# A change to a kernel

A Trainium2 kernel in raw Bass. Each change is traced through the code before it is run; then its result is given, and at the end why.

## The inputs

From the reference program:

~~~python
D_MODEL = 1024
BATCH = 1
SEQ = 1024
DEPTH = 1
DEC_BATCH = 8
DEC_SEQ = 1
PAST_LEN = 8192
PAGE_SIZE = 128
MLA_HEADS = 8
MLA_NOPE = 64
MLA_ROPE = 32
MLA_VDIM = 64
Q_LORA = 384
KV_LORA = 256
HG_HEADS = 4
HG_DK = 128
HG_DV = 128
HG_CHUNK = 32
MLA_WIDTH = MLA_HEADS * MLA_VDIM
HG_QK = HG_HEADS * HG_DK
HG_WIDTH = HG_HEADS * HG_DV
MIX_WIDTH = MLA_WIDTH + HG_WIDTH
OFF_CKV = Q_LORA
OFF_KR = OFF_CKV + KV_LORA
OFF_HG = OFF_KR + MLA_ROPE
IN_COLS = OFF_HG + 2 * HG_QK + 2 * HG_WIDTH
MEM_TOKENS = 256
MEM_HEADS = 4
MEM_HDIM = 128
D_FF = 2816
CONV_W = 3
Q_BLOCK = 128
ROPE_BASE = 10000.0
EPS = 1e-6
kernel_name = 'hybrid_mla_hgrn2_decode_step'
~~~

The reference program's inputs, by name, type and shape:

~~~text
x_prompt: float32 [1, 1024, 1024]
x_sample: float32 [8, 1, 1024]
mem_prompt: float32 [1, 256, 1024]
cache_ckv: float32 [1, 640, 128, 256]
cache_krope: float32 [1, 640, 128, 32]
page_table: int32 [8, 64]
cache_mem_k: float32 [1, 8, 256, 4, 128]
cache_mem_v: float32 [1, 8, 256, 4, 128]
state_hgrn: float32 [1, 8, 4, 128, 128]
state_conv: float32 [1, 8, 2, 2816]
norm_mix: float32 [1, 1024]
w_in: float32 [1, 1024, 2720]
norm_q: float32 [1, 384]
norm_kv: float32 [1, 256]
w_uq: float32 [1, 384, 8, 96]
w_uk: float32 [1, 256, 8, 64]
w_uv: float32 [1, 256, 8, 64]
hg_lb_raw: float32 [2, 512]
norm_hg: float32 [1, 128]
w_out: float32 [1, 1024, 1024]
norm_memx: float32 [1, 1024]
norm_mem: float32 [1, 1024]
w_mq: float32 [1, 1024, 4, 128]
w_mk: float32 [1, 1024, 4, 128]
w_mv: float32 [1, 1024, 4, 128]
w_mo: float32 [1, 4, 128, 1024]
norm_ffn: float32 [1, 1024]
w_up: float32 [1, 1024, 5632]
conv_w: float32 [1, 3, 2816]
conv_b: float32 [1, 2816]
w_down: float32 [1, 2816, 1024]
norm_final: float32 [1024]
~~~

## The kernel

This version passes the check below. Parts that the changes do not touch are left out, as marked.

~~~python
from contextlib import ExitStack
import numpy as np
import concourse.bass as bass
from concourse import mybir
ALU = mybir.AluOpType
ACT = mybir.ActivationFunctionType
AX = mybir.AxisListType.X
F32 = mybir.dt.float32
F32R = mybir.dt.float32r
I32 = mybir.dt.int32
U32 = mybir.dt.uint32
P = 128
D = 1024
KD = D // P
T = 1024
NT = T // P
NS = 8
TT = T + NS
# ... lines 19 to 27 left out
HG = 4
# ... lines 29 to 38 left out
NF = FF // P
# ... lines 40 to 49 left out
FPARTS = [range(0, 5), range(5, 10), range(10, 14), range(14, 18), range(18, 22)]
FSLOTS = 6
# ... lines 52 to 54 left out
def build_program(nc, i, o):
    ctx = ExitStack()
    with ctx:
# ... lines 58 to 66 left out
        def place(start, end, *items):
            out = []
            for name, shape, dt in items:
                out.append(at(name, shape, dt, start))
                start += (size(shape) + 31) // 32 * 32
            assert start <= end, (items[-1][0], start - end)
            return out
        ident = keep("ident", [P, P])
# ... lines 75 to 86 left out
        small = keep("small", [P, 128])
        idx = keep("idx", [P, GT], I32)
        XT0 = top[0]
        XT = keep("XT", [P, KD, TT])
        W0 = top[0]
# ... lines 92 to 97 left out
        SQ = keep("SQ", [P, TT])
# ... lines 99 to 101 left out
        XH = keep("XH", [P, KD, TT], F32R)
        XL = keep("XL", [P, KD, TT], F32R)
        A1 = B0 = top[0]
        B1 = 229344
        PS = ctx.enter_context(nc.psum_tensor("PS", [P, 8, 512], F32))
        xstage = place(B0, B1, *[(f"xstage{n}", [P, D], F32) for n in range(NT + 1)])
# ... lines 108 to 118 stand in the diff
            B0 + HG * TT * 4, B1, ("cqr", [P, KQ, TT], F32), ("ckvT", [P, KV, TT], F32), ("trig", [P, TT], F32),
            ("cqh", [P, KQ, TT], F32R), ("cql", [P, KQ, TT], F32R))
        R1 = B0 + HG * TT * 4
        Q0 = R1 + KQ * TT * 4
        ckh, ckl0 = place(R1, Q0, ("ckh", [P, KV, TT], F32R), ("ckl0", [P, TT], F32R))
        Pr = place(R1, Q0, *[(f"Pr{n}", [P, T], F32) for n in range(2)])
        PT0, = place(R1 + KV * TT * 4, Q0, ("PT0", [P, NT, P], F32))
        MO, V, PT1 = place(Q0, B1, ("MO", [P, 4, TT], F32), ("V", [P, NT, 512], F32), ("PT1", [P, NT, P], F32))
        V1 = Q0 + 4 * TT * 4
        kro, ckvos = place(V1 + 16384, B1, ("kro", [P, NT + 1, ROPE], F32), ("ckvos", [NS, KVL], F32))
        ckvo, = place(S0, S0 + 2 * 4128, ("ckvo", [P, NT, KVL], F32))
        PTr = [PT0, PT1]
        qT, kT = place(A0, A1, ("qT", [P, H, TT], F32), ("kT", [P, H, TT], F32))
# ... lines 132 to 138 left out
        rc0, rk0, KRT0, KPT0 = place(W0, S0, *page(0), ("KRT0", [P, 512], F32), ("KPT0", [P, 1024], F32))
        rc1, rk1, KRT1, KPT1, KPT2, qlatR, qlat, qr = place(
            XT0, W0, *page(1), ("KRT1", [P, 512], F32), *[(f"KPT{n}", [P, 1024], F32) for n in (1, 2)],
            ("qlatR", [P, 2 * KV * 2, NS, H], F32), ("qlat", [P, KV, NS, H], F32), ("qr", [P, NS, H], F32))
        Oacc, sel32, rc2, rk2, rc3, rk3, KPT3, KPT4 = place(
            A0, A1, ("Oacc", [P, NS, KVL + 4], F32), ("sel32", [P, 32], F32), *page(2), *page(3), *[(f"KPT{n}", [P, 1024], F32) for n in (3, 4)])
        pieces, rk4 = place(R1, Q0, ("pieces", [P, 4, 512], F32), ("rk4", [P, GP, ROPE], F32))
        rc4, Og = place(V1, B1, ("rc4", [P, GP, KVL], F32), ("Og", [P, NG, KVL], F32))
        rc, rk = [rc0, rc1, rc2, rc3, rc4], [rk0, rk1, rk2, rk3, rk4]
        KPT, KRT = [KPT0, KPT1, KPT2, KPT3, KPT4], [KRT0, KRT1]
        wukT = at("wukT", [P, H, KVL], F32, XT0 + (GP * (KVL + ROPE) + 512) * 4)
        Ps = place(S0, S0 + 4128, *[(f"Ps{n}", [P, 512], F32) for n in range(2)])
# ... lines 151 to 188 left out
        def sem(name):
            return ctx.enter_context(nc.semaphore(name))
        psum_full = {"d": sem("dense_full"), "r": sem("rec_full")}
        freed = {n: sem(f"freed_{n}") for n in ("v", "s", "ms", "rv", "rs")}
# ... lines 193 to 201 left out
        sb_in, sb_out, hst_out = sem("sb_in"), sem("sb_out"), sem("hst_out")
# ... lines 203 to 205 left out
        b_new, b_exp, b_nexp, chain_new = [sem(n) for n in ("b_new", "b_exp", "b_nexp", "chain_new")]
        gate_new, g_exp, g_den, g_rec, qk_new = [sem(n) for n in ("gate_new", "g_exp", "g_den", "g_rec", "qk_new")]
        o_sq, o_ms, o_rstd = sem("o_sq"), sem("o_ms"), sem("o_rstd")
# ... lines 209 to 212 left out
        xt_out, xt_back = sem("xt_out"), sem("xt_back")
# ... lines 214 to 230 left out
        uses, nth, last_of = {}, {"d": 0, "r": 0, "v": 0, "s": 0, "ms": 0, "rv": 0, "rs": 0}, {}
# ... lines 232 to 240 left out
        def use_dense(key, by="v"):
# ... lines 242 to 248 left out
        def full(eng, key):
            eng.wait_ge(psum_full[uses[key][5]], uses[key][0])
        def emptied(eng, key):
            eng.wait_ge(freed[uses[key][2]], uses[key][3])
        def bank(key, n=0):
            return PS[:, uses[key][1][n], :]
        def chunks(key, lo=0, hi=P, n=CH):
# ... lines 256 to 322 left out
        def weights(j):
            name, k = jobs[j][0], jobs[j][1]
            if in_last(name):
# ... lines 326 to 328 left out
                home, part = (ring_place[job_no[("a", NF - 1)]] + (c - 4) // 2) % 2, slice(512 * (c % 2), 512 * (c % 2) + 512)
# ... lines 330 to 343 left out
        rec_bank = [0]
        def use_rec(key, by):
            rec_bank[0] ^= 1
            use(key, [6 + rec_bank[0]], by)
        def plan_recurrence(h):
            use_rec(("tk", h, 0), "rs"), use_rec(("tk", h, 1), "rs")
# ... lines 350 to 363 stand in the diff
            use_rec(("sot", h), "rv")
        for h in range(HG):
            for name in ("f", "g", "q", "i"):
                use_dense((name, h))
                if (name, h) == ("f", 0):
# ... lines 369 to 499 left out
        def load_weight(sp, j):
# ... lines 501 to 504 left out
            for c0, src in jobs[j][2]:
                m = src.shape[-1]
                sp.dma_start(wtile(wraw, j, jobs[j][1])[:, :, c0:c0 + m], src).then_inc(w_in_sem[j % 2], 16)
# ... lines 508 to 529 left out
        def _(sp):
            sp.dma_start(ident[:, :], i["ident"]).then_inc(ident_in, 16)
# ... lines 532 to 539 left out
            sp.dma_start(kept, XT[:, :, :].rearrange("p k t -> p (k t)")).then_inc(xt_out, 16)
            sp.dma_start(o["conv_sample"][0, :, 0], i["state_conv"][0, :, 1]).then_inc(cs_out, 16)
            for j in range(2, len(jobs)):
                load_weight(sp, j)
                if j == job_no[("out", 1)]:
                    full(sp, ("go", GT - 1))
                    sp.wait_ge(xt_out, 16)
                    sp.dma_start(XT[:, :, :].rearrange("p k t -> p (k t)"), kept).then_inc(xt_back, 16)
                if j % 4 == 2 and 4 < j <= 4 * HG + 2:
# ... lines 549 to 552 left out
                    sp.dma_start(SB[:, :, :], i["state_hgrn"][0, :, h].rearrange("b k v -> k b v")).then_inc(sb_in, 16)
# ... lines 554 to 595 left out
        def sequence_values(eng, step, b):
# ... lines 597 to 600 left out
            eng.tensor_tensor(Oacc[:, b, 0:KVL], Og[:, 0, :], Og[:, 1, :], ALU.add).then_inc(seq_o, 1)
        @block.gpsimd
        def _(gp):
            steps = [0]
            def step(ins):
                steps[0] += 1
                ins.then_inc(pstep, 1)
                gp.wait_ge(pstep, steps[0])
# ... lines 609 to 622 left out
            def load_pages(g):
                if g == 0:
                    emptied(gp, "idx")
                    gp.wait_ge(xt_out, 16)
# ... lines 627 to 641 left out
            gp.memset(small[:, 0:32], 1.0).then_inc(ones_set, 1)
# ... lines 643 to 655 left out
        def _(pe):
            def begin(key):
                for by, n in uses[key][4]:
                    pe.wait_ge(freed[by], n)
            def end(ins, stream="d"):
                ins.then_inc(psum_full[stream], 1)
# ... lines 662 to 694 left out
            def turn(key, tiles):
                begin(key)
                at_ = 0
                for tile in tiles:
                    w = tile.shape[0]
                    ins = pe.transpose(bank(key)[0:tile.shape[1], at_:at_ + w], tile, ident[0:w, 0:w])
                    at_ += w
                end(ins, uses[key][5])
# ... lines 703 to 717 left out
            def hg_turn_keys(h, half):
                pe.wait_ge(qk_new, h + 1)
                turn(("tk", h, half), [t2[:, (4 * half + n) * P:(4 * half + n + 1) * P] for n in range(4)])
            def hg_turn_values(h, half):
                emptied(pe, ("i", h))
                turn(("tv", h, half), [v0[:, (4 * half + n) * P:(4 * half + n + 1) * P] for n in range(4)])
            def hg_scores(h, half):
                key = ("a", h, half)
                begin(key)
                for n in range(4):
# ... lines 728 to 755 stand in the diff
                emptied(pe, ("o", h, half))
                turn(("ot", h, half), [AT[:, half, n, :] for n in range(4)])
            def hg_sample_turn(h):
# ... lines 759 to 776 stand in the diff
            def recurrence(h, slot):
                if slot in (0, 1):
                    hg_turn_keys(h, slot)
                elif slot == 2:
                    hg_scores(h, 0)
                elif slot in (3, 4):
# ... lines 783 to 811 stand in the diff
                    dense((name, h), XH, XL, mix_ready, then=lambda t: recurrence(h - 1, 8 * n + t) if h
                          else sample_sums("mix") if (name, t) == ("g", 0) else None)
                    if (name, h) == ("f", 0):
                        prompt_sums("mix")
            for n, name in enumerate((("cq", 0), ("cq", 1), ("cq", 2), ("ckv", 0))):
                dense(name, XH, XL, mix_ready, then=lambda t: recurrence(HG - 1, 8 * n + t))
# ... lines 818 to 829 left out
            for n in range(NT):
                key = ("v", n)
                begin(key)
                for c in range(KV):
                    ins = pe.matmul(bank(key), ckvT[:, c, n * P:n * P + P], wuv[:, c, :], start=(c == 0), stop=(c == KV - 1))
                end(ins)
                if n < 4:
                    turn(("ckvo", 2 * n), [ckvT[:, c, m * P:m * P + P] for m in (2 * n, 2 * n + 1) for c in range(KV)])
                elif n == 4:
                    begin("kro")
                    for m in range(NT):
                        ins = pe.transpose(bank("kro")[:, m * ROPE:m * ROPE + ROPE], trig[96:P, m * P:m * P + P], ident[96:P, 96:P])
                    end(ins)
# ... lines 843 to 877 left out
            def latent_queries(n):
                if n == 8:
                    pe.wait_ge(wuk_in, 16)
                    pe.wait_ge(xt_out, 16)
# ... lines 882 to 913 left out
            def part_scores(g):
# ... lines 915 to 917 left out
                for r in range(4):
                    q4 = slice(32 * r, 32 * r + 32)
                    pe.matmul(PS[0:H, r, :], qr[q4, b, :], kr[q4, :], start=True, stop=False, skip_group_check=True,
                              tile_position=(32 * r, 0))
# ... lines 922 to 1111 left out
            def end_part(cc, c, part):
# ... lines 1113 to 1117 left out
                for f in part:
                    t, slot, first, final = f - FPARTS[last][0], f % FSLOTS, f == FPARTS[last][0], f == NF - 1
# ... lines 1120 to 1155 left out
        def _(act):
            steps = [0]
            def step(ins):
                steps[0] += 1
                ins.then_inc(sstep, 1)
                act.wait_ge(sstep, steps[0])
            def rstd_rows(key, out, width):
# ... lines 1163 to 1170 left out
                act.activation(out, out, ACT.Exp, scale=-0.5).then_inc(freed["s"], 1)
            def rstd_columns(stage, out, width, between=lambda: None):
# ... lines 1173 to 1175 left out
                act.activation(SS[:, 0:T], PS[:, b:b + 2, :].rearrange("p b n -> p (b n)"), ACT.Identity, bias=eps[:, 0:1], scale=1.0 / width).then_inc(freed["s"], 1)
# ... lines 1177 to 1179 left out
                act.activation(SS[:, T:TT], bank(key)[:, 0:NS], ACT.Identity, bias=eps[:, 0:1], scale=1.0 / width).then_inc(freed["s"], 1)
# ... lines 1181 to 1186 left out
            def split_and_square(stage, gain, src, hi, ready, n):
                for k in range(n):
                    ready(k)
                    act.activation(hi[:, k, :], src[:, k, :], ACT.Copy, scale=gains[:, gain + k:gain + k + 1]).then_inc(hi_done, 1)
                    if k:
                        if k > 1:
                            act.wait_ge(ss_done, ss_before[stage] + k - 1)
                        act.activation(SQ[:, 0:src.shape[2]], src[:, k, :], ACT.Square).then_inc(sq_done, 1)
# ... lines 1195 to 1198 left out
            def x_out(n):
# ... lines 1200 to 1202 left out
                act.activation(XT[:, 0:4, n * P:n * P + w], bank(key)[:, 0:4 * w].rearrange("p (k t) -> p k t", k=4),
                               ACT.Copy).then_inc(freed["s"], 1)
# ... lines 1205 to 1222 left out
            for k in range(KD):
# ... lines 1224 to 1228 left out
                act.activation(XH[:, k, :], XT[:, k, :], ACT.Copy, scale=gains[:, k:k + 1]).then_inc(hi_done, 1)
# ... lines 1230 to 1234 left out
            step(act.activation(small[:, 0:rows], small[:, 0:rows], ACT.Identity, bias=eps[:, 0:1], scale=1.0 / D))
            step(act.activation(small[:, 16:16 + rows], small[:, 0:rows], ACT.Ln))
            act.activation(small[:, 16:16 + rows], small[:, 16:16 + rows], ACT.Exp, scale=-0.5).then_inc(rstd_raw, 1)
# ... lines 1238 to 1240 left out
            b = uses["stat_mix"][1][0]
            act.activation(RB1[:, 0:T], PS[:, b:b + 2, :].rearrange("p b n -> p (b n)"), ACT.Copy).then_inc(freed["s"], 1)
            full(act, ("stat_mix", "samples"))
            act.activation(RB1[:, T:TT], bank("stat_mix")[:, 0:NS], ACT.Copy).then_inc(freed["s"], 1)
            def turned_out(h, name, half, dst):
                key = (name, h, half)
                full(act, key)
                act.activation(dst[:, 4 * half:4 * half + 4, :].rearrange("p n v -> p (n v)"), bank(key), ACT.Copy).then_inc(freed["rs"], 1)
# ... lines 1249 to 1257 stand in the diff
                act.wait_ge(o_ms, 2 * h + half + 1)
# ... lines 1259 to 1268 stand in the diff
                act.wait_ge(ready, n)
                step(act.activation(out, den, ACT.Ln))
                act.activation(out, out, ACT.Exp, scale=-1.0).then_inc(done, 1)
            for h in range(HG + 1):
                r, here = h - 1, h < HG
# ... lines 1274 to 1315 stand in the diff
            act.wait_ge(ss_done, ss_before["q"] + 1)
            act.activation(SQ[:, :], cqr[:, 2, :], ACT.Square).then_inc(sq_done, 1)
            act.wait_ge(ss_done, ss_before["q"] + 2)
            emptied(act, ("ckv", 0))
            act.activation(SQ[:, :], ckvT[:, 0, :], ACT.Square).then_inc(kv_sq, 1)
            act.wait_ge(sb_out, 16 * HG)
            act.wait_ge(hst_out, 16 * HG)
# ... lines 1323 to 1326 left out
            for k in range(KQ):
                act.wait_ge(cq_new, k + 1)
                act.activation(cqh[:, k, :], cqr[:, k, :], ACT.Copy, scale=gains[:, 40 + k:41 + k]).then_inc(hi_done, 1)
            def nope_out(p2):
                key = ("un", p2)
                full(act, key)
                act.activation(by3(qT[0:NOPE, 2 * p2, :]), chunks(key, 0, 64), ACT.Copy, scale=SCALE)
                act.activation(by3(qT[0:NOPE, 2 * p2 + 1, :]), chunks(key, 64, P), ACT.Copy, scale=SCALE).then_inc(freed["s"], 1)
            def rope_keys(heads):
                for h in heads:
                    ins = act.activation(kT[NOPE:QK, h, :], trig[96:P, :], ACT.Copy)
                return ins
            def keys_out(p2):
                key = ("uk", p2)
                full(act, key)
                act.activation(by3(kT[0:NOPE, 2 * p2, :]), chunks(key, 0, 64), ACT.Copy)
                act.activation(by3(kT[0:NOPE, 2 * p2 + 1, :]), chunks(key, 64, P), ACT.Copy).then_inc(freed["s"], 1)
# ... lines 1344 to 1347 left out
            for c in range(KV):
                act.wait_ge(kv_new, c + 1)
                act.activation(ckh[:, c, :], ckvT[:, c, :], ACT.Copy).then_inc(kv_hi, 1)
# ... lines 1351 to 1357 left out
            act.activation(kro[:, 0:NT, :].rearrange("p n r -> p (n r)"), bank("kro")[:, 0:NT * ROPE], ACT.Copy).then_inc(freed["s"], 1)
            full(act, "krs")
            act.activation(kro[0:NS, NT, :], bank("krs")[0:NS, 0:ROPE], ACT.Copy).then_inc(freed["s"], 1)
# ... lines 1361 to 1366 left out
            def exp_scores(n, u):
# ... lines 1368 to 1373 left out
                act.activation(Pr[n % 2][:, 0:w], PS[:, b0:b0 + 2, :].rearrange("p b k -> p (b k)")[:, 0:w], ACT.Exp,
                               bias=small[:, 96 + n % 4:97 + n % 4], accum_out=small[:, 100 + n % 4:101 + n % 4]).then_inc(freed["s"], 1)
            def copy_out(key, out, src):
                full(act, key)
                act.activation(out, src, ACT.Copy).then_inc(freed["s"], 1)
# ... lines 1379 to 1381 left out
            for n, u in enumerate(units):
# ... lines 1383 to 1390 left out
                act.activation(PTr[n % 2][:, 0:m, :].rearrange("p m q -> p (m q)"), bank(("pt", u, 0))[:, 0:m * P], ACT.Copy).then_inc(freed["s"], 1)
                if n + 2 < len(units):
                    exp_scores(n + 2, units[n + 2])
                if h % 2:
                    key = ("po", q, h // 2)
                    full(act, key)
                    act.activation(MO[:, h // 2, q * P:q * P + P], bank(key)[:, 0:P], ACT.Copy).then_inc(freed["s"], 1)
                if n in (8, 10):
                    act.wait_ge(xt_out, 16)
# ... lines 1400 to 1404 left out
            def group_exp(g):
# ... lines 1406 to 1408 left out
                act.activation(Ps[g % 2][:, :].rearrange("p (t r c) -> p r t c", t=4, r=4),
                               bank(("ps", g)).rearrange("p (r t c) -> p r t c", t=4, r=4), ACT.Exp, bias=nmax[:, g:g + 1], accum_out=lsum[:, g:g + 1])\
                   .then_inc(freed["s"], 1)
# ... lines 1412 to 1417 left out
            def cat_high(n):
                t = (n + 4) % KD
                src = MO[:, t, :] if t < 4 else HGO[:, t - 4, :]
                act.activation(CHi[:, t, :], src, ACT.Copy).then_inc(cat_hi, 1)
# ... lines 1422 to 1464 left out
            def memory_exp(n):
# ... lines 1466 to 1472 left out
                ins.then_inc(freed["ms"], 1)
            memory_exp(0)
            memory_exp(1)
            def memory_high(n):
                q, hp = munits[n]
                full(act, ("mpo", n))
                act.activation(omh[:, 2 * hp:2 * hp + 2, q * P:q * P + P], bank(("mpo", n))[:, 0:2 * P].rearrange("p (h q) -> p h q", h=2),
                               ACT.Copy).then_inc(om_hi, 1)
            for n in range(len(munits)):
# ... lines 1482 to 1488 left out
                if n == 12:
                    act.wait_ge(s_max, 1)
                    act.activation(scr[0:32, :], bank("sct")[0:32, 0:MT], ACT.Exp, bias=small[0:32, 40:41],
                                   accum_out=small[0:32, 41:42]).then_inc(freed["s"], 1)
            memory_high(len(munits) - 1)
            full(act, "spo")
            act.activation(omh[:, :, T:TT], bank("spo")[:, 0:32].rearrange("p (h b) -> p h b", b=NS), ACT.Copy).then_inc(om_hi, 1)
# ... lines 1496 to 1499 left out
            for f in range(NF):
# ... lines 1501 to 1504 left out
                act.activation(SQ[:, :], SQ[:, :], ACT.Exp, scale=-1.0).then_inc(conv_seed, 1)
                act.wait_ge(act_new, f + 1)
                act.activation(acth[:, f % FSLOTS, :], ct[:, :], ACT.Copy).then_inc(act_hi, 1)
            def end_rows(cc, c):
# ... lines 1509 to 1512 left out
                else:
                    if c > 2:
                        act.wait_ge(end_ss, (KD - 1) * cc + c - 2)
                    act.activation((SQ, RB2)[c % 2][:, a:b], XT[:, c, a:b], ACT.Square).then_inc(end_sq, 1)
                act.activation(XG[:, c, a:b], XT[:, c, a:b], ACT.Copy, scale=gains[:, 32 + c:33 + c]).then_inc(end_xg, 1)
            def end_rstd(cc):
# ... lines 1519 to 1527 left out
                ins.then_inc(freed["s"], 1)
                emptied(act, key)
            def rows_out(n):
# ... lines 1531 to 1535 left out
                act.activation(yst[n % 4][0:w, 0:512], bank(key)[0:w, :], ACT.Copy, scale=small[0:w, n:n + 1]).then_inc(freed["s"], 1)
# ... lines 1537 to 1555 left out
        def _(ve):
            steps = [0]
            def step(ins):
                steps[0] += 1
                ins.then_inc(vstep, 1)
                ve.wait_ge(vstep, steps[0])
            def bc(ap, axis, n):
                shape = list(ap.shape)
                return ap.unsqueeze(axis).broadcast_to(shape[:axis] + [n] + shape[axis:])
            taken = {"v": 0, "rv": 0}
            def take(ins, by="v"):
                taken[by] += 1
                ins.then_inc(freed[by], 1)
            def take_now(ins, by="v"):
                take(ins, by)
                ve.wait_ge(freed[by], taken[by])
# ... lines 1572 to 1578 left out
            for n in range(NT + 1):
                if n == 4:
                    full(ve, "cst")
                    ve.wait_ge(rows_in, 16 * ROWS)
                    ve.tensor_copy(pager[:, :].rearrange("g (a b) -> g a b", b=8), bc(pages[:, :], 2, 8)).then_inc(pg_new, 1)
# ... lines 1584 to 1587 left out
            def split_and_sum(gain, src, hi, lo, n, before=lambda k: None):
                w = src.shape[2]
                for k in range(n):
# ... lines 1591 to 1597 left out
                    if k:
# ... lines 1599 to 1601 left out
                        ve.tensor_tensor(SS[:, 0:w], SS[:, 0:w], SQ[:, 0:w], ALU.add).then_inc(ss_done, 1)
# ... lines 1603 to 1614 left out
            ve.scalar_tensor_tensor(out=r, in0=var, scalar=1.5, in1=r, op0=ALU.add, op1=ALU.mult).then_inc(rstd_new, 1)
# ... lines 1616 to 1618 left out
            ve.tensor_tensor(SS[:, 0:T].rearrange("p (n t) -> p n t", n=NT), bc(ident[:, :], 1, NT), bc(small[:, 16:24], 2, P), ALU.mult).then_inc(ss_done, 1)
# ... lines 1620 to 1627 left out
            step(ve.memset(RM[:, :], 1.0))
            step(ve.memset(RM[:, :].rearrange("p (c t) -> p c t", t=CK)[:, :, 0:1], 0.0))
            raw = [1]
            def refine(key, r, w=TT):
                if (key, "samples") in uses:
# ... lines 1633 to 1639 left out
                ve.scalar_tensor_tensor(out=r, in0=var, scalar=1.5, in1=r, op0=ALU.add, op1=ALU.mult).then_inc(rstd_new, 1)
# ... lines 1641 to 1643 left out
            def scaled(key, out, r):
                full(ve, key)
                take_now(ve.tensor_tensor(by3(out), chunks(key), by3(r), ALU.mult))
            def hg_denominator(h, t, ready, done):
                ve.wait_ge(ready, h + 1)
                ve.tensor_scalar(t[:, :], t[:, :], EMAX, 1.0, ALU.min, ALU.add).then_inc(done, 1)
            def negative_reciprocal(den, seed):
                step(ve.tensor_tensor(den[:, :], den[:, :], seed[:, :], ALU.mult))
                return ve.scalar_tensor_tensor(out=den[:, :], in0=den[:, :], scalar=2.0, in1=seed[:, :], op0=ALU.subtract, op1=ALU.mult)
            def hg_forget(h):
                ve.wait_ge(f_rec, h + 1)
                negative_reciprocal(t0, t1).then_inc(f_sig, 1)
            def hg_inputs(h):
                ve.wait_ge(f_new, h + 1)
                step(ve.tensor_scalar(t1[:, :], t0[:, :], -1.0, 1.0, ALU.mult, ALU.add))
                ve.tensor_copy(rows_of(h)[:, 0:NS], t1[:, T:TT])
# ... lines 1660 to 1666 stand in the diff
            def hg_sums(h):
                ve.wait_ge(f_log, h + 1)
                for c in range(0, T, P):
                    ins = ve.tensor_tensor_scan(t0[:, c:c + P], RM[:, :], t2[:, c:c + P], 0.0, ALU.mult, ALU.add)
                ins.then_inc(b_new, 1)
            def hg_keys(h):
                q = tq[h % 2]
                ve.wait_ge(b_exp, h + 1)
                ve.tensor_tensor(q[:, 0:T], q[:, 0:T], t2[:, 0:T], ALU.mult)
                step(ve.tensor_copy(dec[:, :], t2[:, 0:T].rearrange("p (c t) -> p c t", t=CK)[:, :, CK - 1]))
                ve.wait_ge(b_nexp, h + 1)
                step(ve.tensor_tensor(t1[:, 0:T], t1[:, 0:T], t0[:, 0:T], ALU.mult))
                ve.tensor_tensor(t2[:, 0:T].rearrange("p (c t) -> p c t", t=CK), t1[:, 0:T].rearrange("p (c t) -> p c t", t=CK),
                                 bc(dec[:, :], 2, CK), ALU.mult).then_inc(qk_new, 1)
            def hg_scores(h, half):
                key = ("a", h, half)
                step(ve.memset(AT[:, half, :, :], 0.0))
# ... lines 1684 to 1704 stand in the diff
            def hg_mean_square(h, half):
                ve.wait_ge(o_sq, 2 * h + half + 1)
                ve.tensor_reduce(smp[:, 16:20], AT[:, half, :, :], AX, ALU.add).then_inc(o_ms, 1)
            def hg_norm(h, half):
                ve.wait_ge(o_rstd, 2 * h + half + 1)
                take_now(ve.tensor_tensor(AT[:, half, :, :], bank(("o", h, half)).rearrange("p (n v) -> p n v", n=4),
                                          bc(smp[:, 20:24], 2, P), ALU.mult), "rv")
            def hg_gated(h, half):
                key = ("ot", h, half)
                full(ve, key)
                g = HGO[:, h, 512 * half:512 * half + 512]
                take_now(ve.scalar_tensor_tensor(out=g, in0=bank(key), scalar=gains[:, 45:46], in1=g, op0=ALU.mult, op1=ALU.mult), "rv")
# ... lines 1717 to 1724 stand in the diff
                    key = ("sk", h, n)
                    full(ve, key)
                    for b in range(4 * n, 4 * n + 4):
                        ins = ve.scalar_tensor_tensor(out=SB[:, b, :], in0=SB[:, b, :], scalar=rows_of(h)[:, NS + b:NS + b + 1],
                                                      in1=bank(key)[:, (b % 4) * P:(b % 4 + 1) * P], op0=ALU.mult, op1=ALU.add)
                    take(ins, "rv")
            def hg_sample_out(h):
# ... lines 1732 to 1739 stand in the diff
            def hg_sample_norm(h):
                ve.wait_ge(os_rstd, h + 1)
                ve.tensor_scalar(OTMP[0:NS, 0, :], OTMP[0:NS, 0, :], OTMP[0:NS, 2, 1:2], None, ALU.mult).then_inc(os_new, 1)
            def hg_sample_gated(h):
                key = ("sot", h)
                full(ve, key)
                g = HGO[:, h, T:TT]
                take_now(ve.scalar_tensor_tensor(out=g, in0=bank(key)[:, 0:NS], scalar=gains[:, 45:46], in1=g, op0=ALU.mult, op1=ALU.mult), "rv")
            ve.wait_ge(lb_exp, 1)
            step(ve.tensor_tensor(lbt[:, 12:16], lbt[:, 4:8], lbt[:, 8:12], ALU.add))
            step(ve.reciprocal(lbt[:, 12:16], lbt[:, 12:16]))
            step(ve.tensor_tensor(lbt[:, 16:20], lbt[:, 4:8], lbt[:, 12:16], ALU.mult))
            step(ve.tensor_scalar(lbt[:, 20:24], lbt[:, 16:20], 1.0, -1.0, ALU.mult, ALU.add))
            emptied(ve, ("stat_mix", "samples"))
            for h in range(HG + 1):
                r, here = h - 1, h < HG
                if h:
                    scaled(("i", r), v0[:, :], RB1[:, :])
                    hg_scores(r, 0)
                    hg_scores(r, 1)
                if here:
                    scaled(("f", h), t0[:, :], RB1[:, :])
                    ve.tensor_copy(smp[:, 0:1], t0[:, 0:1]).then_inc(f_raw, 1)
                    hg_denominator(h, t0, f_exp, f_den)
# ... lines 1764 to 1807 stand in the diff
                ve.wait_ge(sq_done, base + k + 1)
                if k > 1:
                    ve.wait_ge(ss_done, added[0])
                added[0] += 1
                ve.tensor_tensor(SS[:, :], SS[:, :], SQ[:, :], ALU.add).then_inc(ss_done, 1)
# ... lines 1813 to 1823 left out
            ve.tensor_tensor(SS[:, :], SS[:, :], SQ[:, :], ALU.add).then_inc(kv_sum, 1)
# ... lines 1825 to 1828 left out
            take_now(ve.tensor_tensor(by3(cqr[96:P, 2, :]), chunks("kr", 96, P), by3(trig[32:64, :]), ALU.mult))
            step(ve.tensor_tensor(trig[96:P, :], trig[96:P, :], cqr[96:P, 2, :], ALU.add))
# ... lines 1831 to 1874 left out
            def softmax_scale(n, u):
# ... lines 1876 to 1878 left out
                ve.tensor_scalar(Pr[n % 2][:, 0:w], Pr[n % 2][:, 0:w], small[:, 104 + n % 4:105 + n % 4], None, ALU.mult).then_inc(p_new, 1)
# ... lines 1880 to 1940 left out
            def sequence_total(b):
                ve.wait_ge(seq_wd, b + 1)
                step(ve.tensor_tensor(lprod, lsum[:, NG * b:NG * b + NG], wgt, ALU.mult))
                ve.tensor_reduce(Oacc[:, b, KVL:KVL + 1], lprod, AX, ALU.add).then_inc(seq_l, 1)
            emptied(ve, ("S", units[-1]))
            ve.memset(PS[:, 0:4, :], 0.0).then_inc(part_zero, 1)
# ... lines 1947 to 1966 left out
            ve.tensor_copy(expd.rearrange("p (j h) -> p j h", j=4), bc(nMx, 1, 4)).then_inc(c_diff, 1)
            ve.tensor_tensor(wnew[:, 0:H], snew, nMx[:, 0:H], ALU.add).then_inc(c_new, 1)
# ... lines 1969 to 1984 left out
            ve.tensor_tensor(selW, bc(selF[:, NS - 1, :], 1, NG), bc(wgt, 2, 32), ALU.mult).then_inc(sel_new, 1)
# ... lines 1986 to 1990 left out
            ve.wait_ge(freed["v"], taken["v"])
# ... lines 1992 to 2004 left out
            def residual(name):
                def add(k):
# ... lines 2007 to 2036 left out
            ve.tensor_copy(small[0:NS, 44:45], QS[0:NS, 0:1]).then_inc(qs_set, 1)
            def memory_max(n):
                full(ve, ("ms", n))
                c = 2 * (n % 4)
                ve.tensor_reduce(small[:, c:c + 2], bank(("ms", n)).rearrange("p (h m) -> p h m", h=2), AX, ALU.max, negate=True).then_inc(m_max, 1)
            memory_max(0)
            memory_max(1)
            def memory_scale(n):
# ... lines 2045 to 2047 left out
                ve.tensor_tensor(Pm[n % 2][:, :, :], Pm[n % 2][:, :, :], bc(small[:, 16 + c:18 + c], 2, MT), ALU.mult).then_inc(m_new, 1)
# ... lines 2049 to 2054 left out
            for n in range(len(munits)):
# ... lines 2056 to 2059 left out
                if n in sample_at:
                    b = sample_at[n]
                    ve.wait_ge(prod_new, b + 1)
                    ve.tensor_reduce(sc[:, :, MH * b:MH * b + MH], sK[b % 3][:, :, :].rearrange("p t (h e) -> p t h e", h=MH), AX, ALU.add).then_inc(prod_done, 1)
                elif n == 12:
                    full(ve, "sct")
                    ve.tensor_reduce(small[0:32, 40:41], bank("sct")[0:32, 0:MT], AX, ALU.max, negate=True).then_inc(s_max, 1)
                elif n == 13:
                    emptied(ve, "sct")
                    step(ve.reciprocal(small[0:32, 42:43], small[0:32, 41:42]))
                    ve.tensor_scalar(scr[0:32, :], scr[0:32, :], small[0:32, 42:43], None, ALU.mult).then_inc(s_new2, 1)
# ... lines 2071 to 2119 left out
            def end_sum(cc, c):
# ... lines 2121 to 2124 left out
                ve.tensor_tensor(SS[:, a:b], SS[:, a:b], (SQ, RB2)[c % 2][:, a:b], ALU.add).then_inc(end_ss, 1)
# ... lines 2126 to 2153 left out
    half = ROPE // 2
# ... lines 2155 to 2173 left out
    ins, outs = {}, {}
    for name, a in arrays.items():
        ins[name] = nc.dram_tensor(f"in_{name}_dram", a.shape, mybir.dt.from_np(a.dtype), kind="ExternalInput").ap()
# ... lines 2177 to 2181 left out
~~~

## The check

Each version is built for the chip and then run in the instruction-level simulator with its race detector on. The run must end, and the outputs must be finite and agree with the reference within bounds. A version can fail by a data race, a semaphore race, a deadlock, NaN or inf, wrong values, a read of memory that it has not written, or a refusal by the build. The simulator fills memory that was never written with NaN and refuses most reads of bytes that still belong to an earlier tile.

## Change 1, to the kernel above

~~~diff
--- before.py
+++ after.py
@@ -108,11 +108,12 @@
         crow, cvrow, scrow, pages, pager = place(B0 + (NT + 1) * 4096, B1, ("crow", [54, P], F32), ("cvrow", [88, P], F32), ("scrow", [16, FF], F32),
                                                  ("pages", [GT, GP], I32), ("pager", [GT, P], F32))
         HGO, t1, v0, vtok = place(B0, B1, ("HGO", [P, HG, TT], F32), ("t1", [P, TT], F32), ("v0", [P, TT], F32), ("vtok", [P, NT, P], F32))
-        t0, tqa, t2, ketok, U, Sst, AT, RM = place(
+        t0, tqa, t2, ketok, U0, AT, RM = place(
             B0 + (HG + 3) * TT * 4, B1, *[(n, [P, TT], F32) for n in ("t0", "tqa", "t2")], ("ketok", [P, NT, P], F32),
-            ("U", [P, 4, 4, P], F32), ("Sst", [P, 17, P], F32), ("AT", [P, 2, 4, P], F32), ("RM", [P, P], F32))
+            ("U0", [P, 4, 4, P], F32), ("AT", [P, 2, 4, P], F32), ("RM", [P, P], F32))
         lbt, dec, smp = place(atail_at, atail_at + NF * 40, ("lbt", [P, 24], F32), ("dec", [P, 32], F32), ("smp", [P, 64], F32))
-        tq = [tqa, SQ]
+        Sst, U1, gseed = place(XT0, W0, ("Sst", [P, 33, P], F32), ("U1", [P, 4, 4, P], F32), ("gseed", [P, TT], F32))
+        tq, U = [tqa, SQ], [U0, U1]
         SB = at("SB", [P, NS, P], F32, S0 + 4128)
         OTMP = at("OTMP", [P, NS, P], F32, S0 + 3 * 4128)
         (cqr, ckvT, trig, cqh, cql) = place(
@@ -350,14 +351,13 @@
             use_rec(("a", h, 0), "rv")
             use_rec(("tv", h, 0), "rs"), use_rec(("tv", h, 1), "rs")
             use_rec(("a", h, 1), "rv")
-            for c in range(4):
-                use_rec(("u", h, 0, c), "rs")
+            for half in range(2):
+                for c in range(4):
+                    use_rec(("u", h, half, c), "rs")
+            use_rec(("o", h, 0), "rv")
             use_rec(("ts", h), "rv")
+            use_rec(("ot", h, 0), "rv")
             use_rec(("sk", h, 0), "rv"), use_rec(("sk", h, 1), "rv")
-            use_rec(("o", h, 0), "rv")
-            use_rec(("u", h, 1, 0), "rs"), use_rec(("u", h, 1, 1), "rs")
-            use_rec(("ot", h, 0), "rv")
-            use_rec(("u", h, 1, 2), "rs"), use_rec(("u", h, 1, 3), "rs")
             use_rec(("so", h, 0), "rv"), use_rec(("so", h, 1), "rv")
             use_rec(("o", h, 1), "rv")
             use_rec(("ot", h, 1), "rv")
@@ -728,28 +728,31 @@
                     s = slice((4 * half + n) * P, (4 * half + n + 1) * P)
                     ins = pe.matmul(bank(key)[:, n * P:n * P + P], t1[:, s], tq[h % 2][:, s], start=True, stop=True)
                 end(ins, "r")
-            def hg_update(h, half, c):
-                key = ("u", h, half, c)
+            def hg_updates(h, half, c0):
                 emptied(pe, ("tk", h, half))
                 emptied(pe, ("tv", h, half))
-                begin(key)
-                r = slice(32 * c, 32 * c + 32)
+                for c in (c0, c0 + 1):
+                    begin(("u", h, half, c))
                 for n in range(4):
-                    ins = pe.matmul(bank(key)[:, n * P:n * P + P], ketok[r, 4 * half + n, :], vtok[r, 4 * half + n, :],
-                                    start=True, stop=True, tile_position=(32 * c, 0))
-                end(ins, "r")
+                    for c in (c0, c0 + 1):
+                        key, r = ("u", h, half, c), slice(32 * c, 32 * c + 32)
+                        ins = pe.matmul(bank(key)[:, n * P:n * P + P], ketok[r, 4 * half + n, :], vtok[r, 4 * half + n, :],
+                                        start=True, stop=True, tile_position=(32 * c, 0))
+                        if n == 3:
+                            end(ins, "r")
             def hg_out(h, half):
                 key = ("o", h, half)
                 begin(key)
                 emptied(pe, ("a", h, half))
                 pe.wait_ge(chain_new, 2 * h + half + 1)
                 for n in range(4):
+                    pe.matmul(bank(key)[:, n * P:n * P + P], AT[:, half, n, :], vtok[:, 4 * half + n, :], start=(n == 0), stop=False,
+                              skip_group_check=True)
+                for n in range(4):
                     c0 = n * P
-                    pe.matmul(bank(key)[:, c0:c0 + P], AT[:, half, n, :], vtok[:, 4 * half + n, :], start=True, stop=False,
-                              skip_group_check=True)
                     for c in range(4):
                         q = tq[h % 2][:, (4 * half + n) * P + CK * c:(4 * half + n) * P + CK * (c + 1)]
-                        ins = pe.matmul(PS[32 * c:32 * c + 32, uses[key][1][0], c0:c0 + P], q, Sst[:, 4 * n + c, :],
+                        ins = pe.matmul(PS[32 * c:32 * c + 32, uses[key][1][0], c0:c0 + P], q, Sst[:, 16 * half + 4 * n + c, :],
                                         start=False, stop=(c == 3), skip_group_check=True)
                 end(ins, "r")
             def hg_turn_out(h, half):
@@ -759,18 +762,19 @@
                 begin(("ts", h))
                 pe.transpose(bank(("ts", h))[0:NS, 0:P], rows_of(h)[:, 0:NS], ident[:, :])
                 end(pe.transpose(bank(("ts", h))[0:NS, P:2 * P], v0[:, T:TT], ident[:, :]), "r")
-            def hg_sample_update(h, n):
-                key = ("sk", h, n)
+            def hg_sample_update(h):
                 emptied(pe, ("ts", h))
-                begin(key)
-                end(pe.matmul(bank(key), small[0:NS, :], OTMP[0:NS, 4 * n:4 * n + 4, :].rearrange("p b v -> p (b v)"),
-                              start=True, stop=True), "r")
-            def hg_sample_out(h, n):
-                key = ("so", h, n)
-                emptied(pe, ("sk", h, n))
-                begin(key)
-                end(pe.matmul(bank(key)[0:NS, :], tq[h % 2][:, T:TT], SB[:, 4 * n:4 * n + 4, :].rearrange("p b v -> p (b v)"),
-                              start=True, stop=True), "r")
+                begin(("sk", h, 0)), begin(("sk", h, 1))
+                for n in range(2):
+                    r = slice(32 * n, 32 * n + NS)
+                    end(pe.matmul(bank(("sk", h, n)), small[r, :], OTMP[r, 4 * n:4 * n + 4, :].rearrange("p b v -> p (b v)"),
+                                  start=True, stop=True, tile_position=(32 * n, 0)), "r")
+            def hg_sample_out(h):
+                emptied(pe, ("sk", h, 1))
+                begin(("so", h, 0)), begin(("so", h, 1))
+                for n in range(2):
+                    end(pe.matmul(bank(("so", h, n))[32 * n:32 * n + NS, :], tq[h % 2][:, T:TT],
+                                  SB[:, 4 * n:4 * n + 4, :].rearrange("p b v -> p (b v)"), start=True, stop=True), "r")
             def hg_sample_turn_out(h):
                 pe.wait_ge(os_new, h + 1)
                 turn(("sot", h), [OTMP[0:NS, 0, :]])
@@ -783,29 +787,25 @@
                     hg_turn_values(h, slot - 3)
                 elif slot == 5:
                     hg_scores(h, 1)
-                elif slot in (6, 7, 8, 9):
-                    hg_update(h, 0, slot - 6)
-                elif slot == 10:
-                    hg_sample_turn(h)
-                elif slot in (11, 12):
-                    hg_sample_update(h, slot - 11)
+                elif slot in (6, 8):
+                    hg_updates(h, 0, slot - 6)
+                elif slot in (10, 12):
+                    hg_updates(h, 1, slot - 10)
                 elif slot == 14:
                     hg_out(h, 0)
                 elif slot == 15:
-                    hg_update(h, 1, 0)
-                elif slot == 17:
-                    hg_update(h, 1, 1)
-                elif slot == 18:
+                    hg_sample_turn(h)
+                elif slot == 19:
                     hg_turn_out(h, 0)
-                elif slot in (19, 20):
-                    hg_update(h, 1, slot - 17)
-                elif slot in (21, 22):
-                    hg_sample_out(h, slot - 21)
-                elif slot == 24:
+                elif slot == 21:
+                    hg_sample_update(h)
+                elif slot == 23:
+                    hg_sample_out(h)
+                elif slot == 26:
                     hg_out(h, 1)
-                elif slot == 27:
+                elif slot == 30:
                     hg_turn_out(h, 1)
-                elif slot == 29:
+                elif slot == 31:
                     hg_sample_turn_out(h)
             for h in range(HG):
                 for n, name in enumerate(("f", "g", "q", "i")):
@@ -1249,9 +1249,9 @@
             def update_out(h, half, c):
                 key = ("u", h, half, c)
                 full(act, key)
-                if h or half:
-                    act.wait_ge(chain_new, 2 * h + half)
-                act.activation(U[:, c, :, :].rearrange("p n v -> p (n v)"), bank(key), ACT.Copy).then_inc(freed["rs"], 1)
+                if h:
+                    act.wait_ge(chain_new, 2 * (h - 1) + half + 1)
+                act.activation(U[half][:, c, :, :].rearrange("p n v -> p (n v)"), bank(key), ACT.Copy).then_inc(freed["rs"], 1)
             def o_squares(h, half):
                 full(act, ("o", h, half))
                 act.activation(AT[:, half, :, :].rearrange("p n v -> p (n v)"), bank(("o", h, half)), ACT.Square).then_inc(o_sq, 1)
@@ -1259,10 +1259,11 @@
                 rstd(smp[:, 20:24], smp[:, 16:20], DK, o_rstd)
             def states_out(h):
                 act.wait_ge(chain_new, 2 * h + 2)
-                act.dma_start(o["hgrn_prompt"][0, 0, h], Sst[:, 16, :]).then_inc(hst_out, 16)
+                act.dma_start(o["hgrn_prompt"][0, 0, h], Sst[:, 32, :]).then_inc(hst_out, 16)
             def sample_state_out(h):
                 emptied(act, ("sk", h, 1))
                 act.dma_start(o["hgrn_sample"][0, :, h].rearrange("b k v -> k b v"), SB[:, :, :]).then_inc(sb_out, 16)
+            def sample_rstd(h):
                 act.wait_ge(os_ms, h + 1)
                 rstd(OTMP[0:NS, 2, 1:2], OTMP[0:NS, 2, 0:1], DK, os_rstd)
             def reciprocal_seed(out, den, ready, done, n):
@@ -1274,42 +1275,42 @@
                 if h:
                     turned_out(r, "tk", 0, ketok), turned_out(r, "tk", 1, ketok)
                     turned_out(r, "tv", 0, vtok), turned_out(r, "tv", 1, vtok)
-                    update_out(r, 0, 0), update_out(r, 0, 1), update_out(r, 0, 2)
+                    update_out(r, 0, 0), update_out(r, 0, 1)
                 if here:
                     act.wait_ge(f_raw, h + 1)
                     act.activation(t0[:, :], t0[:, :], ACT.Exp, scale=-1.0).then_inc(f_exp, 1)
                 if h:
-                    update_out(r, 0, 3)
+                    update_out(r, 0, 2), update_out(r, 0, 3)
                 if here:
                     if h:
                         full(act, ("a", r, 1))
                     reciprocal_seed(t1[:, :], t0[:, :], f_den, f_rec, h + 1)
                 if h:
-                    o_squares(r, 0)
+                    for c in range(4):
+                        update_out(r, 1, c)
                 if here:
                     act.wait_ge(f_sig, h + 1)
                     act.activation(t0[:, :], t0[:, :], ACT.Identity, bias=lbt[:, 16 + h:17 + h], scale=lbt[:, 20 + h:21 + h]).then_inc(f_new, 1)
-                if h:
-                    update_out(r, 1, 0), update_out(r, 1, 1)
-                if here:
                     act.wait_ge(f_new, h + 1)
                     act.activation(t2[:, 0:T], t0[:, 0:T], ACT.Ln).then_inc(f_log, 1)
+                if h:
+                    o_squares(r, 0)
+                    states_out(r)
+                if here:
                     act.wait_ge(g_raw, h + 1)
                     act.activation(v0[:, :], HGO[:, h, :], ACT.Exp, scale=-1.0).then_inc(g_exp, 1)
+                    if not h:
+                        act.wait_ge(xt_out, 16)
+                    reciprocal_seed(gseed[:, :], v0[:, :], g_den, g_rec, h + 1)
                 if h:
-                    update_out(r, 1, 2), update_out(r, 1, 3)
+                    sample_state_out(r)
                 if here:
                     act.wait_ge(b_new, h + 1)
                     act.activation(t2[:, 0:T], t0[:, 0:T], ACT.Exp).then_inc(b_exp, 1)
                     act.activation(t0[:, 0:T], t0[:, 0:T], ACT.Exp, scale=-1.0).then_inc(b_nexp, 1)
                 if h:
+                    sample_rstd(r)
                     o_squares(r, 1)
-                    states_out(r)
-                    sample_state_out(r)
-                if here:
-                    if h:
-                        full(act, ("o", r, 1))
-                    reciprocal_seed(tq[(h + 1) % 2][:, :], v0[:, :], g_den, g_rec, h + 1)
             emptied(act, ("sot", HG - 1))
             act.activation(SS[:, :], cqr[:, 0, :], ACT.Square).then_inc(sq_done, 1)
             act.activation(SQ[:, :], cqr[:, 1, :], ACT.Square).then_inc(sq_done, 1)
@@ -1660,7 +1661,7 @@
                 step(ve.tensor_copy(rows_of(h)[:, NS:2 * NS], t0[:, T:TT]))
             def hg_gate(h):
                 ve.wait_ge(g_rec, h + 1)
-                step(negative_reciprocal(v0, tq[(h + 1) % 2]))
+                step(negative_reciprocal(v0, gseed))
                 g = HGO[:, h, :]
                 ve.scalar_tensor_tensor(out=g, in0=g, scalar=-1.0, in1=v0[:, :], op0=ALU.mult, op1=ALU.mult).then_inc(gate_new, 1)
                 ve.wait_ge(gate_new, h + 1)
@@ -1684,21 +1685,20 @@
                 full(ve, key)
                 take(ve.copy_predicated(AT[:, half, :, :], bc(hmask[:, :], 1, 4), bank(key).rearrange("p (n t) -> p n t", n=4)), "rv")
             def hg_chain(h, half):
-                if half:
-                    full(ve, ("o", h, 0))
-                    step(ve.tensor_copy(Sst[:, 0, :], Sst[:, 16, :]))
-                else:
+                if not half:
                     if h:
                         full(ve, ("o", h - 1, 1))
                         ve.wait_ge(hst_out, 16 * h)
+                    else:
+                        ve.wait_ge(xt_out, 16)
                     step(ve.memset(Sst[:, 0, :], 0.0))
                 emptied(ve, ("u", h, half, 3))
                 for n in range(4):
                     for c in range(4):
-                        k = 4 * n + c
-                        ins = ve.scalar_tensor_tensor(out=Sst[:, k + 1, :], in0=Sst[:, k, :], scalar=dec[:, 16 * half + k:16 * half + k + 1],
-                                                      in1=U[:, c, n, :], op0=ALU.mult, op1=ALU.add)
-                        if k < 15:
+                        k = 16 * half + 4 * n + c
+                        ins = ve.scalar_tensor_tensor(out=Sst[:, k + 1, :], in0=Sst[:, k, :], scalar=dec[:, k:k + 1],
+                                                      in1=U[half][:, c, n, :], op0=ALU.mult, op1=ALU.add)
+                        if k % 16 < 15:
                             step(ins)
                 ins.then_inc(chain_new, 1)
                 ve.wait_ge(chain_new, 2 * h + half + 1)
@@ -1717,8 +1717,12 @@
             def hg_sample_rows(h):
                 key = ("ts", h)
                 full(ve, key)
-                ve.tensor_copy(small[0:NS, :], bank(key)[0:NS, 0:P])
-                take_now(ve.tensor_tensor(OTMP[0:NS, :, :], bc(bank(key)[0:NS, P:2 * P], 1, NS), bc(ident[0:NS, 0:NS], 2, P), ALU.mult), "rv")
+                for n in range(2):
+                    r = slice(32 * n, 32 * n + NS)
+                    ve.tensor_copy(small[r, :], bank(key)[0:NS, 0:P])
+                    ins = ve.tensor_tensor(OTMP[r, 4 * n:4 * n + 4, :], bc(bank(key)[0:NS, P:2 * P], 1, 4),
+                                           bc(ident[0:NS, 4 * n:4 * n + 4], 2, P), ALU.mult)
+                take_now(ins, "rv")
             def hg_sample_states(h):
                 ve.wait_ge(sb_in, 16 * (h + 1))
                 for n in range(2):
@@ -1732,8 +1736,8 @@
                 for n in range(2):
                     key = ("so", h, n)
                     full(ve, key)
-                    take_now(ve.tensor_tensor(OTMP[32:32 + NS, 4 * n:4 * n + 4, :], bank(key)[0:NS, :].rearrange("p (b v) -> p b v", b=4),
-                                              bc(ident[0:NS, 4 * n:4 * n + 4], 2, P), ALU.mult), "rv")
+                    take_now(ve.tensor_tensor(OTMP[32:32 + NS, 4 * n:4 * n + 4, :], bank(key)[32 * n:32 * n + NS, :].rearrange("p (b v) -> p b v", b=4),
+                                              bc(ident[32 * n:32 * n + NS, 36 * n:36 * n + 4], 2, P), ALU.mult), "rv")
                 step(ve.tensor_reduce(OTMP[0:NS, 0, :], OTMP[32:32 + NS, :, :].rearrange("p b v -> p v b"), AX, ALU.add))
                 step(ve.tensor_tensor(OTMP[0:NS, 1, :], OTMP[0:NS, 0, :], OTMP[0:NS, 0, :], ALU.mult))
                 ve.tensor_reduce(OTMP[0:NS, 2, 0:1], OTMP[0:NS, 1, :], AX, ALU.add).then_inc(os_ms, 1)
@@ -1764,44 +1768,45 @@
                 else:
                     scaled(("cq", 0), cqr[:, 0, :], RB1[:, :])
                 if h:
-                    hg_sample_rows(r)
                     hg_chain(r, 0)
-                    hg_sample_states(r)
                 if here:
                     hg_forget(h)
                 if h:
+                    hg_chain(r, 1)
                     hg_mean_square(r, 0)
+                    hg_sample_rows(r)
                     hg_norm(r, 0)
                 if here:
                     hg_inputs(h)
+                if h:
+                    hg_gated(r, 0)
+                if here:
                     scaled(("g", h), HGO[:, h, :], RB1[:, :])
                     ve.tensor_copy(smp[:, 1:2], HGO[:, h, 0:1]).then_inc(g_raw, 1)
                 else:
                     scaled(("cq", 1), cqr[:, 1, :], RB1[:, :])
                 if h:
-                    hg_gated(r, 0)
+                    hg_sample_states(r)
                 if here:
                     hg_denominator(h, v0, g_exp, g_den)
                     hg_sums(h)
                 if h:
-                    hg_chain(r, 1)
                     hg_sample_out(r)
-                    hg_mean_square(r, 1)
                 if here:
                     scaled(("q", h), tq[h % 2][:, :], RB1[:, :])
                 else:
                     scaled(("cq", 2), cqr[:, 2, :], RB1[:, :])
                 if h:
+                    hg_sample_norm(r)
+                    hg_mean_square(r, 1)
                     hg_norm(r, 1)
-                    hg_sample_norm(r)
                 if here:
                     hg_keys(h)
                 if h:
                     hg_gated(r, 1)
+                    hg_sample_gated(r)
                 if here:
                     hg_gate(h)
-                if h:
-                    hg_sample_gated(r)
             base = split_no[0]
             split_no[0] += KQ
             for k in range(1, KQ):
~~~

### Trace

1. Hunks in order.
 - Layout: `Sst` grows to 33 rows and moves with new `U1` and `gseed` to XT0..W0; `U` becomes `[U0, U1]`.
 - `plan_recurrence`: reorders users of PSUM banks 6 and 7, and so the "rv" counts.
 - PE: `hg_updates` in row-tile pairs, `hg_out` with one start, merged `hg_sample_update` and `hg_sample_out`.
 - `recurrence`: new slot numbers.
 - ACT: `update_out` waits, `states_out` row 32, `sample_rstd` split off, `gseed` seed, new loop order.
 - DVE: `hg_gate` reads `gseed`; `hg_chain` uses 33 states; sample rows go to partitions 0..7 and 32..39; new loop order.

2. Space. `Sst` is 33*128*4 = 16896 bytes, `U1` is 8192 and `gseed` is 1032*4 = 4128, in all 29216. XT holds 8*1032*4 = 33024, so `place(XT0, W0, ...)` fits. In the B region the list loses `Sst` and shrinks.

3. Are the bytes of XT free? They are copied out under `xt_out`. DVE's first `Sst` write waits `ve.wait_ge(xt_out, 16)` when h is 0. ACT waits `xt_out` before writing `gseed`, and `U1` is written later on ACT, in the h = 1 trip. The start is covered. The end depends on when `rc1` and `wukT`, which overlap these bytes, are loaded; the printed `load_pages` shows `emptied(gp, "idx")` and `xt_out`, and the lines that would settle later loads are left out. This stays open.

4. Bank plan for head 0, where `rec_bank[0] ^= 1` makes the first bank 7: tk0 7, tk1 6, a0 7, tv0 6, tv1 7, a1 6; u half 0 is 7, 6, 7, 6 and half 1 the same; o0 7, ts 6, ot0 7, sk0 6, sk1 7, so0 6, so1 7, o1 6, ot1 7, sot 6. That is 24 uses, so each head repeats the pattern.

5. PE order against the plan. Slots 6, 8, 10, 12 issue u half 0 and half 1; 14 o0; 15 ts; 19 ot0; 21 sk0 and sk1; 23 so0 and so1; 26 o1; 30 ot1; 31 sot. The order of `psum_full["r"]` increments equals the plan.

6. Do the paired row tiles collide? In `hg_updates`, c0 and c0+1 sit in banks 7 and 6, so the two row tiles of a pair never share a bank. The Trainium skill's PSUM page warns only of two row tiles in one bank. In `hg_sample_update` the tiles at rows 0 and 32 write banks 6 and 7. Closed.

7. `hg_out` now has `start=(n == 0)`. The start matmul clears the bits of the whole bank over all four quadrants; n = 1, 2, 3 find clear bits and overwrite their own 128 columns; the `Sst` matmuls with `start=False` then add. The same PSUM page supports this idiom. Closed.

8. "rs" order. Plan: tk0, tk1, tv0, tv1, u half 0 c 0..3, u half 1 c 0..3. ACT: four `turned_out`, `update_out(r, 0, 0)` to `(r, 0, 3)`, then the half 1 loop. They agree.

9. "rv" order. The counts from the plan for head 0 are a0 1, a1 2, o0 3, ts 4, ot0 5, sk0 6, sk1 7, so0 8, so1 9, o1 10, ot1 11, sot 12. DVE in the trip h = 1, r = 0 runs `hg_scores` twice (1, 2), both chains, `hg_mean_square(r, 0)`, `hg_sample_rows(r)`, `hg_norm(r, 0)`, `hg_gated(r, 0)`. `hg_mean_square` increments only `o_ms`. `hg_sample_rows` ends with `take_now(ins, "rv")`, which raises `freed["rv"]` to 3. `hg_norm` then raises it to 4. The plan has o0 as 3 and ts as 4, so the two are swapped. `take` carries no key, so nothing puts them back.

10. Does any waiter rely on o0 being 3? `hg_turn_out` has `emptied(pe, ("o", h, half))`, which waits `freed["rv"]` >= 3, and then `turn(("ot", h, half), [AT[:, half, n, :] ...])`. The wait is met by `hg_sample_rows`, before `hg_norm` has written `AT[:, 0]`. `begin(("ot", 0, 0))` guards bank 7; its previous planned user is o0, the same count 3.

11. Could another wait hold PE back at slot 19? The preceding recurrence slot, 15, waits for bank 6's u user on "rs" and, inside `hg_sample_turn`, for nothing of `hg_norm`. Slot 21 waits for ts at count 4, which would cover the norm, but it comes after slot 19. The dense job around slots 16 to 23 is ("q", 1); its visible bank waits concern "v" takes of earlier dense results, and the ("g", 1) take comes after the norm. Whether ("q", 1) needs that one rests on `use_dense`, whose body is left out. ("g", 1) is the immediately preceding dense job and a double-buffered dense bank set would wait for ("f", 1), which DVE takes ahead of the chains. The "rv" counter itself gives no order.

12. What happens then. Between the two takes DVE waits `o_rstd`, which needs ACT to answer `o_ms`, so the gap is real. PE at count 3 may transpose `AT[:, 0]`, still holding the squares, while `hg_norm` writes it; and PE may write bank 7 while `hg_norm` reads `bank(("o", 0, 0))`, also bank 7. That is an SBUF read against a write and a PSUM bank conflict, with no semaphore between them. Each head has the swap.

13. Is it a semaphore race instead? Both increments come from DVE in order, each followed by a wait on its own count, so which one meets the wait is fixed. It is simply the wrong one.

14. Remaining "rv" order: ot0, sk0, sk1, so0, so1, o1, ot1, sot is taken in that order by `hg_gated`, `hg_sample_states`, `hg_sample_out`, `hg_norm(r, 1)`, `hg_gated(r, 1)`, `hg_sample_gated`. It agrees.

15. Sample operands. so1 lands in PSUM partitions 32..39 and is masked by `ident[32:40, 36:40]`, whose diagonal selects samples 4..7; sk1 reads `small[32:40]` and `OTMP[32:40, 4:8]`, both written by `hg_sample_rows`. `hg_sample_out` rewrites OTMP at 32 after the sk results are taken. Legal and ordered.

16. Deadlock check: sk1's bank waits for ot0 (5), taken before `hg_sample_states`; so1's waits for sk1; o1's waits for so0 (8), taken before `hg_norm(r, 1)`. No cycle appears.

17. Weighing: the swapped release of o0 and ts leaves the ot0 transpose unordered with `hg_norm` in `AT` and bank 7, in every head. It is met before any overlap with later XT users from step 3, which is only possible. With a race detector on, a data race is the forecast; wrong values would only be a later symptom.

Verdict before the run: it fails with a data race (chance of passing: 5 in 100).

### Result

The version failed with a data race.

~~~text
PsumBankConflict: PSUM bank conflict (core 0): DVE READ(PS) and the earlier PE WRITE(PS) both use PSUM bank 7, partitions 0-31, and nothing orders them: the earlier instruction is PE instruction #650 and engine DVE is only synchronized with PE instructions through #610.
Prior Instruction I-2484 :  PE Matmult out=[dt.float32@PS_set+3968:[[4096, 128], [1, 128]]] in=[dt.float32@ident_49_set:[[128, 128], [1, 128]], dt.float32@AT_99_set+384:[[1024, 128], [1, 128]]] start_tensor_calc=True stop_tensor_calc=True is_transpose=True tile_size=(128, 128) tile_position=(0, 0)  update:S[rec_full]++1
Current Instruction I-18752 : DVE TensorTensor wait:S[o_rstd]>=1 out=[dt.float32@AT_99_set:[[1024, 128], [1, 512]]] in=[dt.float32@PS_set+3584:[[4096, 128], [1, 512]], dt.float32@smp_103_set+20:[[64, 128], [1, 4], [0, 128]]] op=AluOpType.mult  update:S[freed_rv]++1
~~~

## Trying a fix

Steps 9 to 12 found this fault. PE #650, I-2484, is the last `ot` transpose, PS+3968 in bank 7; I-18752 is `hg_norm` reading PS+3584. With `plan_recurrence` kept, the repair must make count 3 the release of `o`, so `hg_norm(r, 0)` must precede `hg_sample_rows(r)`.

~~~diff
--- before.py
+++ after.py
@@ -1775,6 +1775,6 @@
                     hg_chain(r, 1)
                     hg_mean_square(r, 0)
+                    hg_norm(r, 0)
                     hg_sample_rows(r)
-                    hg_norm(r, 0)
                 if here:
                     hg_inputs(h)
~~~

DVE now takes `o` half 0 as the third "rv" release and `ts` as the fourth, as planned, in every head. `hg_norm` needs only `o_rstd`, which ACT produces without waiting for the sample rows, so no cycle appears. `hg_sample_rows` still precedes `hg_inputs` and `g_raw`, which protects its sources. The main risk is a hidden overlap: left-out loads into `rc1` or `wukT` may meet the new tiles in XT's bytes, which the first stop could have hidden. Chance of passing: 66 in 100.

The patched version failed with a data race.

~~~text
RaceCondition: Single-core race (core 0)
WRITE(cqr_109) without proper synchronization with prior op READ(vtok_93) which is PE instruction #1915, but this WRITE is only synchronized with PE instructions through #1887.
Prior Instruction I-4048 :  PE Matmult wait:S[chain_new]>=8 out=[dt.float32@PS_set+3072:[[4096, 128], [1, 128]]] in=[dt.float32@vtok_93_set+512:[[1024, 128], [1, 128]], dt.float32@AT_99_set+512:[[1024, 128], [1, 128]]] start_tensor_calc=True stop_tensor_calc=False tile_size=(128, 128) tile_position=(0, 0) 
Current Instruction I-19313 : DVE TensorTensor wait:S[dense_full]>=42 out=[dt.float32@cqr_109_set+2064:[[3096, 128], [1, 1032]]] in=[dt.float32@PS_set+1536:[[4096, 128], [512, 3], [1, 344]], dt.float32@RB1_70_set:[[1032, 128], [1, 1032]]] op=AluOpType.mult  update:S[freed_v]++1
~~~

### A second try, on top of the first

The first fault is gone: the run passes the bank 7 conflict, and a fault it hid now shows. PE #1915 waits `chain_new` >= 8, so it is in `hg_out(3, 1)` and reads `vtok` into bank 6. The DVE write starts at element 2064 = 2*1032, so it is `scaled(("cq", 2), cqr[:, 2, :], ...)`. Both `cqr[:, 2, :]` and `vtok` start at B0 + (HG + 2) * TT * 4. Formerly `hg_mean_square(r, 1)` waited `o_sq`, behind ACT's `full` of `o`, before this write. The change moved it behind the write. A repair must make DVE await `("o", r, 1)` first; only the last trip's `else` branch reuses `vtok`. The `cq` 1 write over `v0` already follows `full` of `ts` in `hg_sample_rows`.

~~~diff
--- before.py
+++ after.py
@@ -1796,4 +1796,5 @@
                     scaled(("q", h), tq[h % 2][:, :], RB1[:, :])
                 else:
+                    full(ve, ("o", r, 1))
                     scaled(("cq", 2), cqr[:, 2, :], RB1[:, :])
                 if h:
~~~

`full` of `("o", 3, 1)` follows every read of `vtok` in PE order, so the overwrite is ordered. A cycle is the new risk: `hg_out(3, 1)` sits at slot 26, inside the `ckv` 0 job. That job likely reuses banks 0 to 2, freed by the `cq` 1 take, while `cq` 2 holds 3 to 5; bank 6 is freed in `hg_sample_out`. No release count changes. Later page loads over `Sst`, `U1` and `gseed` remain the larger unknown. Chance of passing: 68 in 100.

The patched version passed the check.

The run confirms both repairs together; it was not run on a chip. They cure the faults: DVE takes o0 before ts, as planned, and reads o1's completion before it overwrites `vtok`. In each head the sample rows now wait for `hg_norm(r, 0)`; in the last trip, taking ("cq", 2) waits for `hg_out(3, 1)`. The second forecast's view of the `ckv` 0 banks was a guess at left-out lines. The run reported no overlap with later page loads.

## Why change 1 failed

The "rv" releases carry no key, so DVE must take them in the order of `plan_recurrence`. That rule comes from the code; the bank rule comes from the Trainium skill's PSUM page. In the original kernel ts, sk0, sk1, o0 was both planned and taken.

The second rule is also from the code: tiles placed on the same bytes need an order between the old reads and the new write. A wait by DVE on o1 supplies it, since `hg_out` signals after its last matmul.

A chip would be harmed by the first fault: the early transpose can overwrite o0 and read unnormalised `AT`, and an overlapping access raises `PSUM_COLLISION` (not run). By the second, `hg_out` could read `cq` values in place of `vtok`.

The trace in hindsight. Step 9 decided it, by comparing the order of DVE takes with the planned "rv" counts; steps 10 and 12 carried it to bank 7 and `AT`. The trace missed the hazard on `vtok`, which a comparison of the waits before each write to shared bytes, in the old order and in the new, would have shown. Steps 3 and 11 rested on left-out lines. The first message settles step 11's doubt about `use_dense`: nothing orders the PE write and the DVE read, so no dense wait held PE back until `hg_norm` had read. Step 12's second conflict, on `AT`, is likely, as the message names only the bank; the first repair removes it too, since count 3 then stands for `hg_norm`. The late reuse of XT in step 3 raised no report in the patched version, which keeps that layout.

To carry over. When a change reorders the planned users of a shared counting semaphore, or the instructions that release them, list the planned counts beside the order in which the releasing engine really increments, because an increment without a key frees whichever user holds that count. When it moves a wait behind a write, check which tiles share the written bytes and whether that wait was what ordered their last reads.
